# Two conditioned layers with mLSTM and convolution branches, prompt and sample tokens

A Trainium2 kernel in Tile, and a series of changes to it. Each change is traced through the code, then its result is given.

The kernel runs `L` = 2 layers over `T` = 520 token columns, with the 1024 features held as 8 groups of 128 partitions. The weights and activations that `dense` takes are split into a high and a low `F32R` part, and it adds three matmuls per feature group into a PSUM tile that an `evac` callback reads out. The conditioning vectors come in six chunks: `ada_mul` multiplies a loaded weight chunk and copies the result to `asb`, and the `tail` closure it returns writes four columns of `mod` and, for chunks 2 and 3, four columns of `sa`. The large activations and the chunk weights share the tags `xc`, `q`, `k`, `v`, `u`, `hh` and `hl` of the pool `big`, so a later tile of a tag takes over the bytes of an earlier one. The framework derives all waits from the reads and writes that the code traces.

## The inputs

The reference program's inputs, by name, type and shape:

~~~text
x_prompt: float32 [1, 512, 1024]
x_sample: float32 [8, 1, 1024]
c_prompt: float32 [1, 1024]
c_sample: float32 [8, 1024]
state_mlstm_C: float32 [2, 8, 4, 256, 256]
state_mlstm_n: float32 [2, 8, 4, 256]
state_mlstm_m: float32 [2, 8, 4]
state_mlstm_conv: float32 [2, 8, 3, 1024]
state_conv: float32 [2, 8, 30, 1024]
w_ada: float32 [2, 1024, 3072]
b_ada: float32 [2, 3072]
norm_w: float32 [2, 1024]
w_in: float32 [2, 1024, 7168]
mconv_w: float32 [2, 4, 1024]
mconv_b: float32 [2, 1024]
w_q: float32 [2, 4, 256, 256]
w_k: float32 [2, 4, 256, 256]
w_v: float32 [2, 4, 256, 256]
w_gate: float32 [2, 3072, 8]
b_gate: float32 [2, 8]
gn_w: float32 [2, 1024]
skip: float32 [2, 1024]
w_br_m: float32 [2, 1024, 1024]
cconv_w: float32 [2, 31, 1024]
cconv_b: float32 [2, 1024]
cln_w: float32 [2, 1024]
cln_b: float32 [2, 1024]
w_br_c: float32 [2, 1024, 1024]
w_out: float32 [2, 1024, 1024]
final_norm_w: float32 [1024]
~~~

## The kernel

This version passes the check below. Parts that the changes do not touch are left out, as marked.

~~~python
from contextlib import ExitStack
import numpy as np
import concourse.bacc as bacc
import concourse.bass as bass
import concourse.tile as tile
from concourse import mybir
from concourse.bass_utils import run_bass_kernel_spmd
from concourse.masks import make_identity
F32 = mybir.dt.float32
F32R = mybir.dt.float32r
I32 = mybir.dt.int32
AF = mybir.ActivationFunctionType
ALU = mybir.AluOpType
AX = mybir.AxisListType
PSUM = bass.MemoryType.PSUM
DRAM = bass.MemoryType.DRAM
L = 2
D = 1024
KT = D // 128
TP = 512
TS = 8
T = TP + TS
HT = T // 2
QT = T // 4
H = 4
DH = 256
# ... lines 27 to 30 left out
EPS = 1e-6
NEG = -1e30
NPAIR = 40
RAWB = 2
S8B = 3
WB = 3
T5B = 4
LOW = 1000
KO = 5
O_BADA = 0
O_NORM = 24
O_WG = 0
O_MCB = O_WG + 192
O_GN = O_MCB + 8
O_SKIP = O_GN + 8
O_CCB = O_SKIP + 8
O_CLW = O_CCB + 8
O_CLB = O_CLW + 8
O_MCW = O_CLB + 8
O_CCW = O_MCW + KT * W4
NV = O_CCW + KT * W31
PR_GAB = 0
PR_XM = 8
PR_ZM = 12
PR_GMB = 16
PR_ZC = 24
PR_GC = 28
PR_BRC = 32
PR_OUT = 36
def build(nc, tc, ctx, ap):
    def pool(name, bufs=1, **kw):
        return ctx.enter_context(tc.tile_pool(name=name, bufs=bufs, **kw))
# ... lines 63 to 71 left out
    ident = const.tile([128, 128], F32, name="ident")
    make_identity(nc, ident)
    sel32 = const.tile([128, 32], F32, name="sel32")
    selt = tmp.tile([128, 32], F32, tag="t520", bufs=T5B, name="selt")
# ... lines 76 to 78 left out
    unused = const.tile([128, 1], F32, name="unused")
    v.tensor_reduce(out=unused, in_=sel32[:, 0:S0], op=ALU.add, axis=AX.X)
    ones = const.tile([128, 128], F32, name="ones")
    v.memset(ones, 1.0)
    selg = const.tile([128, 48], F32, name="selg")
# ... lines 84 to 88 left out
    selr = const.tile([48, 16], F32R, name="selr")
# ... lines 90 to 92 left out
    identr = const.tile([128, 128], F32R, name="identr")
    s.copy(identr, ident)
    mneg0 = tmp.tile([128, 128], F32, tag="t520", bufs=T5B, name="mneg0")
# ... lines 96 to 98 left out
    mneg = const.tile([128, 128], F32R, name="mneg")
    s.copy(mneg, mneg0)
    mk = const.tile([16, TP], F32, name="mk")
# ... lines 102 to 105 left out
    fnw = const.tile([128, KT], F32, name="fnw")
    nc.sync.dma_start(fnw, ap["fnw"])
    zq = const.tile([128, KT * TS * TS + 32], F32, name="zq")
    v.memset(zq, 0.0)
    ur = const.tile([48, TP], F32R, name="ur")
    v.memset(ur.bitcast(F32), 0.0)
    vtok = const.tile([128, V1], F32, name="vtok")
    v.memset(vtok, 1.0)
    def pm(name, tag="m", bufs=3):
        return psp.tile([128, 512], F32, tag=tag, bufs=bufs, name=name)
    HALF = (slice(0, HT), slice(HT, T))
    def t520(name):
        return tmp.tile([128, T], F32, tag="t520", bufs=T5B, name=name)
    def rsqrt(vv, shape, tag):
        yi = sml.tile(shape, I32, tag="yi" + tag, bufs=1, name="yi")
        t = sml.tile(shape, F32, tag="yt" + tag, bufs=1, name="yt")
        y = yi.bitcast(F32)
        v.tensor_scalar(out=yi, in0=vv.bitcast(I32), scalar1=-0.5, scalar2=1597463007.0,
                        op0=ALU.mult, op1=ALU.add)
        for _ in range(3):
            v.tensor_tensor(out=t, in0=y, in1=y, op=ALU.mult)
            v.scalar_tensor_tensor(out=t, in0=t, scalar=-0.5, in1=vv, op0=ALU.mult, op1=ALU.mult)
            v.scalar_tensor_tensor(out=y, in0=t, scalar=1.5, in1=y, op0=ALU.add, op1=ALU.mult)
        return y
    def split_w(src, n, w=1024):
        out = []
        for i in range(n):
            sl = wts.tile([128, w], F32, tag="raw", bufs=RAWB, name="raw")
            nc.sync.dma_start(sl, src[:, i * w:(i + 1) * w])
            hi = wts.tile([128, w], F32R, tag="whi", bufs=WB, name="whi")
            lo = wts.tile([128, w], F32R, tag="wlo", bufs=WB, name="wlo")
            s.copy(hi, sl)
            g.tensor_tensor(out=lo, in0=sl, in1=hi.bitcast(F32), op=ALU.subtract)
            out.append((hi, lo))
        return out
    def dense(w, xh, xl, nk, evac):
        hi, lo = w
        for c in range(2):
            p = pm("pd", "d")
            n = 0
            for k in range(nk):
                ws = slice(k * 128, (k + 1) * 128)
                for a, b in ((hi, xh), (hi, xl), (lo, xh)):
                    mm = te.matmul(p[:, 0:HT], a[:, ws], b[:, k, HALF[c]], start=(n == 0), stop=(n == 3 * nk - 1))
                    n += 1
            evac(HALF[c], p[:, 0:HT])
        return mm
    def col_sums(acc, src, first, last):
        for j in range(4):
            te.matmul(acc[32 * j:32 * j + 32, 0:QT], ones[:, 0:32], src[:, j * QT:(j + 1) * QT],
                      start=first, stop=last)
    def col_bcast(src, name):
        ps = []
        for c in range(2):
            p = pm(name)
            for j in range(2):
                te.matmul(p[:, j * QT:(j + 1) * QT],
                          ident[:, 64 * c + 32 * j:64 * c + 32 * j + 1].to_broadcast([128, 128]), src,
                          start=True, stop=True)
            ps.append(p[:, 0:HT])
        return ps
    def sum_sq(x):
        acc = pm("rms")
        for k in range(KT):
            sq = t520("sq")
            s.activation(sq, x[:, k, :], AF.Square)
            col_sums(acc, sq, k == 0, k == KT - 1)
        return acc
    def rstd_of(acc):
        var = sml.tile([128, QT], F32, tag="var", bufs=1, name="var")
        v.tensor_scalar(out=var, in0=acc[:, 0:QT], scalar1=1.0 / D, scalar2=EPS, op0=ALU.mult, op1=ALU.add)
        return rsqrt(var, [128, QT], "q")
    cT = const.tile([128, KT, 32], F32, name="cT")
    v.memset(cT, 0.0)
    cin = tmp.tile([128, KT, 9], F32, tag="t520", bufs=T5B, name="cin")
    nc.sync.dma_start(cin, ap["cT"])
    s.activation(cT[:, :, 0:9], cin, AF.Silu)
    def dense_pair(w0, w1, xh, xl, evac0, evac1, hook):
        accs = []
        for i, w in enumerate((w0, w1)):
            for c in range(2):
                p = pm("pd", "d") if i == 0 else pm("pd", "cv", 2)
                accs.append((w, c, p, (evac0, evac1)[i]))
        def step(acc, k):
            (hi, lo), c, p, _ = acc
            ws = slice(k * 128, (k + 1) * 128)
            for i, (a, b) in enumerate(((hi, xh), (hi, xl), (lo, xh))):
                te.matmul(p[:, 0:HT], a[:, ws], b[:, k, HALF[c]], start=(k == 0 and i == 0),
                          stop=(k == KT - 1 and i == 2))
        for k in range(KO):
            for acc in accs:
                step(acc, k)
            hook(k)
        for acc in accs:
            for k in range(KO, KT):
                step(acc, k)
            acc[3](HALF[acc[1]], acc[2][:, 0:HT])
    def ada_start(l):
        avec = sml.tile([128, 32], F32, tag="avec", bufs=2, name="avec")
        nc.sync.dma_start(avec, ap["avec"][l])
        mod = sml.tile([128, 24, 9], F32, tag="mod", bufs=2, name="mod")
        sa = sml.tile([128, KT, 9], F32, tag="sa", bufs=2, name="sa")
        return avec, mod, sa
    def ada_load(l, c, tag):
        raw = big.tile([128, 4, 2, 512], F32, tag=tag, name="wada")
        for kp in range(0, 4, 2):
            nc.sync.dma_start(raw[:, kp:kp + 2], ap["w_ada"][l, c, kp:kp + 2].rearrange("a p k c -> p a k c"))
        return raw
    def ada_chunk(l, adas, c, tag, ps=("m", 3)):
        return ada_mul(adas, c, ada_load(l, c, tag), ps)
    def ada_mul(adas, c, raw, ps=("m", 3)):
        vec, mod, sa = adas
        acc = pm("ada", *ps)
        for k in range(KT):
            r = 32 * (k % 4)
            te.matmul(acc[r:r + 32, :], cT[:, k, :], raw[:, k // 2, k % 2, :], start=(k < 4), stop=(k >= 4))
        asb = t520("asb")
        s.copy(asb[:, 0:512], acc)
        def tail():
            pt = pm("adat", *ps)
            ks = slice(c * 4, c * 4 + 4)
            for i in range(4):
                te.matmul(pt[:, i * 9:i * 9 + 9], asb[:, i * 128:(i + 1) * 128], sel32[:, 0:9], start=True, stop=True)
            v.tensor_tensor(out=mod[:, ks, :], in0=pt[:, 0:36].rearrange("p (m r) -> p m r", r=9),
                            in1=vec[:, O_BADA + c * 4:O_BADA + c * 4 + 4].unsqueeze(2).to_broadcast([128, 4, 9]),
                            op=ALU.add)
            if c in (2, 3):
                o = (c - 2) * 4
                v.scalar_tensor_tensor(out=sa[:, o:o + 4, :], in0=mod[:, ks, :], scalar=1.0,
                                       in1=vec[:, O_NORM + o:O_NORM + o + 4].unsqueeze(2).to_broadcast([128, 4, 9]),
                                       op0=ALU.add, op1=ALU.mult)
        return tail
    def pcol(vec, o, k):
        return vec[:, o + k:o + k + 1]
    def split_act(hi, lo, src, eng=None):
        s.copy(hi, src)
        (eng or v).tensor_tensor(out=lo, in0=src, in1=hi.bitcast(F32), op=ALU.subtract)
    x = big.tile([128, KT, T], F32, tag="xc", name="x")
    for k in range(0, KT, 2):
        nc.sync.dma_start(x[:, k:k + 2], ap["x"][:, k:k + 2])
    acc = sum_sq(x)
    x_src = ap["x"]
    adas = ada_start(0)
    for l in range(L):
        avec, mod, sa = adas
        if l == 0:
            raws = [ada_load(l, 2, "q"), ada_load(l, 0, "v")]
        w01 = split_w(ap["wst"][l, PR_GAB], 2)
        rb = col_bcast(rstd_of(acc), "rb")
        if l == 0:
            raws += [ada_load(l, 3, "k"), ada_load(l, 1, "q")]
            for k in range(KT):
                for c in range(2):
                    v.tensor_tensor(out=x[:, k, HALF[c]], in0=x[:, k, HALF[c]], in1=rb[c], op=ALU.mult)
            for i in range(2):
                ada_mul(adas, 2 - 2 * i, raws[i], ("d", 3))()
        hh = big.tile([128, KT, T], F32R, tag="hh", name="hh")
        hl = big.tile([128, KT, T], F32R, tag="hl", name="hl")
        def norm_in(k):
            t = t520("hx")
            if l == 0:
                s.activation(hh[:, k, 0:TP], x[:, k, 0:TP], AF.Identity, scale=sa[:, k, 0:1], bias=mod[:, k, 0:1])
                v.tensor_scalar(out=t[:, 0:TP], in0=x[:, k, 0:TP], scalar1=sa[:, k, 0:1], scalar2=mod[:, k, 0:1],
                                op0=ALU.mult, op1=ALU.add)
                v.tensor_tensor(out=hl[:, k, 0:TP], in0=t[:, 0:TP], in1=hh.bitcast(F32)[:, k, 0:TP], op=ALU.subtract)
            else:
                for c in range(2):
                    v.scalar_tensor_tensor(out=t[:, HALF[c]], in0=x[:, k, HALF[c]], scalar=sa[:, k, 0:1], in1=rb[c],
                                           op0=ALU.mult, op1=ALU.mult)
                s.activation(hh[:, k, 0:TP], t[:, 0:TP], AF.Identity, bias=mod[:, k, 0:1])
                v.scalar_tensor_tensor(out=hl[:, k, 0:TP], in0=t[:, 0:TP], scalar=mod[:, k, 0:1],
                                       in1=hh.bitcast(F32)[:, k, 0:TP], op0=ALU.add, op1=ALU.subtract)
            if k % 4 == 0:
                ks = slice(k, k + 4)
                hs = sml.tile([128, 4, TS], F32, tag="hs", bufs=2, name="hs")
                v.tensor_tensor(out=hs, in0=x[:, ks, TP:T], in1=sa[:, ks, 1:9], op=ALU.mult)
                if l:
                    v.tensor_tensor(out=hs, in0=hs, in1=rb[1][:, HT - TS:HT].unsqueeze(1).to_broadcast([128, 4, TS]),
                                    op=ALU.mult)
                v.tensor_tensor(out=hs, in0=hs, in1=mod[:, ks, 1:9], op=ALU.add)
                split_act(hh[:, ks, TP:T], hl[:, ks, TP:T], hs)
        def hook(k):
            if l == 0 and k == 1:
                raws.append(ada_mul(adas, 3, raws[2], ("d", 3)))
            if l == 0 and k == 3:
                raws.pop()()
                ada_mul(adas, 1, raws[3])()
                for k in range(4, KT):
                    norm_in(k)
        for k in range(KT if l else 4):
            norm_in(k)
        filler = []
        def fill(n):
            with tc.high_priority(offset=-LOW):
                for _ in range(min(n, len(filler))):
                    filler.pop(0)()
        vec = sml.tile([128, NV], F32, tag="vec", bufs=1, name="vec")
        nc.sync.dma_start(vec, ap["vec"][l])
        rows = sml.tile([48, 9], F32, tag="rows", bufs=1, name="rows")
        nc.sync.dma_start(rows, ap["rows"][l])
        u = None
        utail = sml.tile([128, KT, W31 - 1], F32, tag="utail", name="utail")
        def conv31_sample(k):
            us = sml.tile([128, W31, TS], F32, tag="us", bufs=2, name="us")
            nc.sync.dma_start(us[:, 0:W31 - 1], ap["conv"][l, k])
            v.tensor_copy(us[:, W31 - 1], u[:, k, TP:T])
            nc.sync.dma_start(ap["o_conv_s"][l, k], us[:, 1:W31])
            pr = tmp.tile([128, W31, TS], F32, tag="t520", bufs=T5B, name="upr")
            cw = vec[:, O_CCW + k * W31:O_CCW + (k + 1) * W31]
            v.tensor_tensor(out=pr, in0=us, in1=cw.unsqueeze(2).to_broadcast([128, W31, TS]), op=ALU.mult)
            v.tensor_reduce(out=u[:, k, TP:T], in_=pr.rearrange("p w b -> p b w"), op=ALU.add, axis=AX.X)
            v.tensor_scalar(out=u[:, k, TP:T], in0=u[:, k, TP:T], scalar1=pcol(vec, O_CCB, k), scalar2=None,
                            op0=ALU.add)
        def conv31_tasks(k):
            acc = []
            def wcol(sft):
                o = O_CCW + k * W31 + W31 - 1 - sft
                return vec[:, o:o + 1]
            def first():
                acc.extend(psp.tile([128, TP], F32, tag="cv", bufs=2, name="cv") for _ in range(2))
                v.tensor_scalar(out=acc[0], in0=u[:, k, 0:TP], scalar1=wcol(0), scalar2=pcol(vec, O_CCB, k),
                                op0=ALU.mult, op1=ALU.add)
            def second():
                v.memset(acc[1][:, 0:2], 0.0)
                v.tensor_scalar(out=acc[1][:, 2:TP], in0=u[:, k, 0:TP - 2], scalar1=wcol(2), scalar2=None,
                                op0=ALU.mult)
            def tap(a, sft):
                v.scalar_tensor_tensor(out=acc[a][:, sft:TP], in0=u[:, k, 0:TP - sft], scalar=wcol(sft),
                                       in1=acc[a][:, sft:TP], op0=ALU.mult, op1=ALU.add)
            def last():
                o = t520("co")
                v.scalar_tensor_tensor(out=o[:, 1:TP], in0=u[:, k, 0:TP - 1], scalar=wcol(1),
                                       in1=acc[1][:, 1:TP], op0=ALU.mult, op1=ALU.add)
                v.tensor_copy(u[:, k, 0:1], acc[0][:, 0:1])
                v.tensor_tensor(out=u[:, k, 1:TP], in0=acc[0][:, 1:TP], in1=o[:, 1:TP], op=ALU.add)
            return [first, second] + [lambda sft=sft: tap(1 - sft % 2, sft) for sft in range(3, W31)] + [last]
        def gab(k, raw=False, w=None):
            wb, wa = w or split_w(ap["wst"][l, PR_GAB + k], 2)
            sg = t520("sg")
            def evb(c, p):
                if raw:
                    s.copy(sg[:, c], p)
                else:
                    s.activation(sg[:, c], p, AF.Sigmoid)
            def eva(c, p):
                v.tensor_tensor(out=u[:, k, c], in0=p, in1=sg[:, c], op=ALU.mult)
            mm = None
            if w:
                dense_pair(wb, wa, hh, hl, evb, eva, hook)
            else:
                dense(wb, hh, hl, KT, evb)
                if raw:
                    s.activation(sg, sg, AF.Sigmoid)
                mm = dense(wa, hh, hl, KT, eva)
            g.tensor_copy(utail[:, k, :], u[:, k, TP - W31 + 1:TP])
            conv31_sample(k)
            filler.extend(conv31_tasks(k))
            if k == KT - 1:
                nc.sync.dma_start(ap["o_conv_p"][l], utail)
            return mm
        mtail = sml.tile([128, KT, W4 - 1], F32, tag="mtail", name="mtail")
        def proj(w, src, dst, h, sc):
            for m in range(2):
                wm = tuple(a[:, m * 256:(m + 1) * 256] for a in w)
                if sc is None:
                    dense(wm, src[:, 0], src[:, 1], 2, lambda c, p: s.copy(dst[:, 2 * h + m, c], p))
                else:
                    dense(wm, src[:, 0], src[:, 1], 2,
                          lambda c, p: s.activation(dst[:, 2 * h + m, c], p, AF.Copy, scale=sc))
        def do_xm(h):
            ws = split_w(ap["wst"][l, PR_XM + h], 2)
            xm = s8.tile([128, 2, T], F32, tag="s4", bufs=2, name="xm")
            xms = s8.tile([128, 2, 2, T], F32R, tag="s8", bufs=S8B, name="xms")
            acs = sml.tile([128, 2, TS], F32, tag="acs", bufs=2, name="acs")
            for j in range(2):
                k = 2 * h + j
                def ev(c, p):
                    s.copy(xm[:, j, c], p)
                    s.copy(xms[:, 0, j, c], p)
                dense(ws[j], hh, hl, KT, ev)
                v.tensor_tensor(out=xms[:, 1, j], in0=xm[:, j], in1=xms.bitcast(F32)[:, 0, j], op=ALU.subtract)
                g.tensor_copy(mtail[:, k, :], xm[:, j, TP - W4 + 1:TP])
                cw = O_MCW + k * W4
                ac = pm("ac")
                s.activation(ac, xm[:, j, 0:TP], AF.Copy, scale=vec[:, cw + 3:cw + 4])
                for sft in range(1, W4):
                    v.scalar_tensor_tensor(out=ac[:, sft:TP], in0=xm[:, j, 0:TP - sft],
                                           scalar=vec[:, cw + 3 - sft:cw + 4 - sft], in1=ac[:, sft:TP],
                                           op0=ALU.mult, op1=ALU.add)
                s.activation(xc[:, k, 0:TP], ac, AF.Silu, bias=pcol(vec, O_MCB, k))
            xw = sml.tile([128, 2, W4, TS], F32, tag="xw", bufs=2, name="xw")
            nc.sync.dma_start(xw[:, :, 0:W4 - 1], ap["mconv"][l, h])
            v.tensor_copy(xw[:, :, W4 - 1], xm[:, :, TP:T])
            nc.sync.dma_start(ap["o_mconv_s"][l, h], xw[:, :, 1:W4])
            xp = sml.tile([128, 2, W4, TS], F32, tag="xp", bufs=2, name="xp")
            cw = vec[:, O_MCW + 2 * h * W4:O_MCW + (2 * h + 2) * W4].rearrange("p (j w) -> p j w", j=2)
            v.tensor_tensor(out=xp, in0=xw, in1=cw.unsqueeze(3).to_broadcast([128, 2, W4, TS]), op=ALU.mult)
            v.tensor_reduce(out=acs, in_=xp.rearrange("p j w b -> p j b w"), op=ALU.add, axis=AX.X)
            for j in range(2):
                s.activation(xc[:, 2 * h + j, TP:T], acs[:, j], AF.Silu, bias=pcol(vec, O_MCB, 2 * h + j))
            return xms
        def do_v(h, xms):
            proj(split_w(ap["wqkv"][l, h][:, 1024:1536], 1, 512)[0], xms, vv, h, None)
        def do_qk(h):
            w = split_w(ap["wqkv"][l, h][:, 0:1024], 1)[0]
            xcs = s8.tile([128, 2, 2, T], F32R, tag="s8", bufs=S8B, name="xcs")
            for j in range(2):
                k = 2 * h + j
                s.copy(xcs[:, 0, j], xc[:, k, :])
                v.tensor_tensor(out=xcs[:, 1, j], in0=xc[:, k, :], in1=xcs.bitcast(F32)[:, 0, j], op=ALU.subtract)
                g.tensor_scalar(out=xc[:, k, :], in0=xc[:, k, :], scalar1=pcol(vec, O_SKIP, k), scalar2=1.0,
                                op0=ALU.mult, op1=ALU.mult)
            proj(tuple(a[:, 0:512] for a in w), xcs, q, h, None)
            proj(tuple(a[:, 512:1024] for a in w), xcs, kk, h, DH ** -0.5)
        u = big.tile([128, KT, T], F32, tag="u", name="u")
        gab(0, w=w01)
        if l == 0:
            gtails = [ada_chunk(l, adas, 4, "v"), ada_chunk(l, adas, 5, "k")]
        for tail in gtails:
            tail()
        xc = big.tile([128, KT, T], F32, tag="xc", name="xc")
        q = big.tile([128, KT, T], F32, tag="q", name="q")
        kk = big.tile([128, KT, T], F32, tag="k", name="kk")
        vv = big.tile([128, KT, T], F32, tag="v", name="vv")
        xms = {0: do_xm(0)}
        for h in range(H):
            if h + 1 < H:
                xms[h + 1] = do_xm(h + 1)
            else:
                gab(1)
            fill(10)
            do_v(h, xms.pop(h))
            do_qk(h)
            fill(8)
        nc.sync.dma_start(ap["o_mconv_p"][l], mtail)
        gsb = t520("gsb")
        g4 = s8.tile([48, 4, T], F32, tag="s8", bufs=S8B, name="g4")
        gif, ge, gw, logf = (g4[:, i, :] for i in range(4))
        sxt = s8.tile([48, 2 * T], F32, tag="s4", bufs=2, name="sxt")
# ... lines 445 to 448 left out
        srcs = [(t, k) for t in range(3) for k in range(KT)]
        for c in HALF:
            pg = pm("pg")
            for r in range(6):
                for j in range(4):
                    t, k = srcs[r * 4 + j]
                    o = O_WG + (t * 8 + k) * 8
                    te.matmul(pg[32 * j:32 * j + 32, 0:HT], vec[:, o:o + 32], (q, kk, vv)[t][:, k, c],
                              start=(r == 0), stop=(r == 5))
            s.copy(gsb[:, c], pg[:, 0:HT])
# ... lines 459 to 482 left out
        lms = sml.tile([16, TS], F32, name="lms")
        mn = sml.tile([16, TS], F32, name="mn")
# ... lines 485 to 487 left out
        sx = sml.tile([16, 3, TS], F32, name="sx")
# ... lines 489 to 500 left out
        stT = sml.tile([128, 4, 48], F32, name="stT")
        v.tensor_copy(stT, pt[:, 0:192].rearrange("p (b r) -> p b r", b=4))
        en = sml.tile([128, 4, 4], F32, name="en")
# ... lines 504 to 509 left out
        bc = sml.tile([128, 2, 4, TS], F32, name="bc")
        v.tensor_copy(bc, psc[:, 0:256].rearrange("p (a h c) -> p a h c", a=2, h=4)[:, :, :, S0:32])
        sp = sml.tile([128, 3], F32, name="sp")
# ... lines 513 to 519 left out
        prod = tmp.tile([128, KT, 32], F32, tag="t520", bufs=T5B, name="prod")
# ... lines 521 to 526 left out
        qk = sml.tile([128, 1], F32, name="qk")
        v.tensor_copy(qk, pv_[:, 256:257])
        vsc = dr.tile([TS, H, V1], F32, name="vsc", tag="vsc", bufs=2)
# ... lines 530 to 534 left out
        wsk = sml.tile([128, H, 2, TS], F32, name="wsk")
        v.tensor_tensor(out=wsk, in0=kk[:, :, TP:T].rearrange("p (h j) b -> p h j b", h=H),
                        in1=bc[:, 1].unsqueeze(2).to_broadcast([128, H, 2, TS]), op=ALU.mult)
        qc = sml.tile([128, V1], F32, name="qc")
        def sample(b):
            cb = s8.tile([128, KT, V1], F32, tag="s8", bufs=S8B, name="cb")
            nc.sync.dma_start(cb, ap["C0"][l, b])
            vb = s8.tile([128, H, V1], F32, tag="s4", bufs=2, name="vb")
# ... lines 543 to 562 left out
        NG = 4 * H + 1
        hvs = [kk[:, 2 * h:2 * h + 2, :].rearrange("p a c -> p (a c)")[:, 0:4 * V1].rearrange(
            "p (a c) -> p a c", a=4) for h in range(H)]
        mv = sml.tile([128, NG, 2], F32, name="mv")
        dn = sml.tile([128, NG], F32, name="dn")
        scl = sml.tile([128, 2, NG], F32, name="scl")
        def stats(o, src, enx):
            n = src.shape[1]
            for a in range(n):
                bs = sml.tile([128, 6], F32, tag="bst", bufs=2, name="bst")
                v.bn_stats(bs, src[:, a, 0:DH])
                v.bn_aggr(mv[:, o + a], bs)
            den = src[:, :, DH]
            v.scalar_tensor_tensor(out=dn[:, o:o + n], in0=den, scalar=-1.0, in1=enx, op0=ALU.mult, op1=ALU.max)
            v.tensor_tensor(out=dn[:, o:o + n], in0=dn[:, o:o + n], in1=den, op=ALU.max)
        def norm_scales():
            v.tensor_scalar(out=dn, in0=dn, scalar1=1e21, scalar2=EPS ** 0.5, op0=ALU.min, op1=ALU.mult)
            v.tensor_tensor(out=dn, in0=dn, in1=dn, op=ALU.mult)
            v.tensor_tensor(out=dn, in0=dn, in1=mv[:, :, 1], op=ALU.add)
            y = rsqrt(dn, [128, NG], "g")
            v.tensor_copy(scl[:, 0], y)
            v.scalar_tensor_tensor(out=scl[:, 1], in0=mv[:, :, 0], scalar=-1.0, in1=y, op0=ALU.mult, op1=ALU.mult)
        def normalise(o, src):
            for a in range(src.shape[1]):
                g.tensor_scalar(out=src[:, a, 0:DH], in0=src[:, a, 0:DH], scalar1=scl[:, 0, o + a:o + a + 1],
                                scalar2=scl[:, 1, o + a:o + a + 1], op0=ALU.mult, op1=ALU.add)
        NB = [TP - 128 * i for i in range(4)]
        OB = [0, 512, 896, 1152]
        def mlstm(h):
            v1 = tmp.tile([128, 4, V1], F32, tag="v1", bufs=1, name="v1")
            g.memset(v1[:, :, DH:V1], 1.0)
            P = tmp.tile([128, 1280], F32, tag="P", bufs=1, name="P")
            ws = sml.tile([128, 4], F32, tag="wsl", bufs=2, name="wsl")
# ... lines 596 to 610 left out
            def tok_major(src, a):
                p = pm("ptok")
                for b in range(2):
                    for j in range(2):
                        o = (b * 2 + j) * 128
                        t0 = (2 * a + b) * 128
                        te.transpose(p[:, o:o + 128], src[:, 2 * h + j, t0:t0 + 128], ident)
                return p
# ... lines 619 to 622 left out
            for a in range(2):
                p = tok_major(kk, a)
                kt = tmp.tile([128, 2, DH], F32, tag="t520", bufs=T5B, name="kw")
# ... lines 626 to 636 left out
            for j in range(2):
# ... lines 638 to 641 left out
                cf = tmp.tile([128, V1], F32, tag="t520", bufs=T5B, name="cf")
# ... lines 643 to 645 left out
        def mlstm_out(h):
            hv = hvs[h]
            for j in range(2):
                pt = pm("pth")
                for a in range(4):
                    te.transpose(pt[:, a * 128:(a + 1) * 128], hv[:, a, j * 128:(j + 1) * 128], ident)
                xs = xc[:, 2 * h + j, 0:TP]
                v.scalar_tensor_tensor(out=xs, in0=pt, scalar=pcol(vec, O_GN, 2 * h + j), in1=xs,
                                       op0=ALU.mult, op1=ALU.add)
# ... lines 655 to 661 left out
        s1 = sml.tile([128, 1], F32, name="s1")
        v.tensor_tensor(out=s1, in0=sp[:, 1:2], in1=qk, op=ALU.mult)
        nt = tmp.tile([128, V1], F32, tag="t520", bufs=T5B, name="nt")
# ... lines 665 to 673 left out
        hsm = sml.tile([128, H, 2, TS], F32, name="hsm")
# ... lines 675 to 688 left out
        hmh = big.tile([128, KT, T], F32R, tag="q", name="hmh")
        hml = big.tile([128, KT, T], F32R, tag="k", name="hml")
        for m0 in range(0, KT, 2):
            ws = split_w(ap["wst"][l, PR_ZM + m0 // 2], 2)
            for j in range(2):
                m = m0 + j
                sz = t520("sz")
                dense(ws[j], hh, hl, KT, lambda c, p: s.activation(sz[:, c], p, AF.Silu))
                v.tensor_tensor(out=xc[:, m, :], in0=xc[:, m, :], in1=sz, op=ALU.mult)
                split_act(hmh[:, m, :], hml[:, m, :], xc[:, m, :])
                fill(10)
        def layer_norm():
            acc = pm("lnm")
            for k in range(KT):
                col_sums(acc, u[:, k, :], k == 0, k == KT - 1)
            mean = sml.tile([128, QT], F32, tag="mean", bufs=1, name="mean")
            v.tensor_scalar(out=mean, in0=acc[:, 0:QT], scalar1=1.0 / D, scalar2=None, op0=ALU.mult)
            mb = col_bcast(mean, "mb")
            acc = pm("lnv")
            for k in range(KT):
                for c in range(2):
                    v.tensor_tensor(out=u[:, k, HALF[c]], in0=u[:, k, HALF[c]], in1=mb[c], op=ALU.subtract)
                sq = t520("lsq")
                s.activation(sq, u[:, k, :], AF.Square)
                col_sums(acc, sq, k == 0, k == KT - 1)
            rb = col_bcast(rstd_of(acc), "lrb")
            for k in range(KT):
                for c in range(2):
                    v.scalar_tensor_tensor(out=u[:, k, HALF[c]], in0=u[:, k, HALF[c]], scalar=pcol(vec, O_CLW, k),
                                           in1=rb[c], op0=ALU.mult, op1=ALU.mult)
                s.activation(u[:, k, :], u[:, k, :], AF.Silu, bias=pcol(vec, O_CLB, k))
        mrg = big.tile([128, KT, T], F32, tag="v", name="mrg")
        for m in range(KT):
            wg, wb = split_w(ap["wst"][l, PR_GMB + m], 2)
            sg = t520("sgm")
            dense(wg, hh, hl, KT, lambda c, p: s.activation(sg[:, c], p, AF.Sigmoid))
            dense(wb, hmh, hml, KT,
                  lambda c, p: v.tensor_tensor(out=mrg[:, m, c], in0=p, in1=sg[:, c], op=ALU.mult))
            fill(16)
        sgc = big.tile([128, KT, T], F32, tag="k", name="sgc")
        for m0 in range(0, KT, 2):
            ws = split_w(ap["wst"][l, PR_GC + m0 // 2], 2)
            for j in range(2):
                mm = dense(ws[j], hh, hl, KT, lambda c, p: s.activation(sgc[:, m0 + j, c], p, AF.Sigmoid))
            fill(16)
            if m0 == 2:
                fill(1000)
                with tc.issue_after(mm.ins):
                    layer_norm()
        zh = big.tile([128, KT, T], F32R, tag="xc", name="zh")
        zl = big.tile([128, KT, T], F32R, tag="q", name="zl")
        for m0 in range(0, KT, 2):
            ws = split_w(ap["wst"][l, PR_ZC + m0 // 2], 2)
            for j in range(2):
                m = m0 + j
                sz = t520("szc")
                dense(ws[j], hh, hl, KT, lambda c, p: s.activation(sz[:, c], p, AF.Silu))
                v.tensor_tensor(out=u[:, m, :], in0=u[:, m, :], in1=sz, op=ALU.mult)
                split_act(zh[:, m, :], zl[:, m, :], u[:, m, :])
        mh = big.tile([128, KT, T], F32R, tag="hh", name="mh")
        ml = big.tile([128, KT, T], F32R, tag="hl", name="ml")
        for m0 in range(0, KT, 2):
            ws = split_w(ap["wst"][l, PR_BRC + m0 // 2], 2)
            for j in range(2):
                m = m0 + j
                t = t520("yc")
                dense(ws[j], zh, zl, KT,
                      lambda c, p: v.tensor_tensor(out=t[:, c], in0=p, in1=sgc[:, m, c], op=ALU.mult))
                v.tensor_tensor(out=mrg[:, m, :], in0=mrg[:, m, :], in1=t, op=ALU.add)
                split_act(mh[:, m, :], ml[:, m, :], mrg[:, m, :])
        x = big.tile([128, KT, T], F32, tag="xc", name="xr")
        if l + 1 < L:
            xd = dr.tile([128, KT, T], F32, name="xd")
            adas = ada_start(l + 1)
        acc = pm("rmsn")
        for m0 in range(0, KT, 2):
            ws = split_w(ap["wst"][l, PR_OUT + m0 // 2], 2)
            for j in range(2):
                m = m0 + j
                xo = t520("xo")
                nc.sync.dma_start(xo, x_src[:, m, :])
                gate = mod[:, 16 + m, 0:1]
                ts_ = sml.tile([128, TS], F32, tag="ots", bufs=2, name="ots")
                def ev(c, p):
                    n = HT if c is HALF[0] else HT - TS
                    v.scalar_tensor_tensor(out=x[:, m, c.start:c.start + n], in0=p[:, 0:n], scalar=gate,
                                           in1=xo[:, c.start:c.start + n], op0=ALU.mult, op1=ALU.add)
                    if n < HT:
                        v.tensor_tensor(out=ts_, in0=p[:, n:HT], in1=mod[:, 16 + m, 1:9], op=ALU.mult)
                        v.tensor_tensor(out=x[:, m, TP:T], in0=ts_, in1=xo[:, TP:T], op=ALU.add)
                dense(ws[j], mh, ml, KT, ev)
                if l + 1 < L:
                    nc.sync.dma_start(xd[:, m, :], x[:, m, :])
                sq = t520("sqo")
                s.activation(sq, x[:, m, :], AF.Square)
                col_sums(acc, sq, m == 0, m == KT - 1)
            if l + 1 < L and m0 in (4, 6):
                tail()
            if l + 1 < L and m0 in (2, 4):
                tail = ada_chunk(l + 1, adas, *((2, "q"), (3, "v"))[m0 // 4])
        if l + 1 < L:
            tails = [ada_chunk(l + 1, adas, 0, "k"), ada_chunk(l + 1, adas, 1, "u")]
            for tail in tails:
                tail()
            gtails = [ada_chunk(l + 1, adas, 4, "q"), ada_chunk(l + 1, adas, 5, "v")]
            x_src = xd
    rb = col_bcast(rstd_of(acc), "frb")
    for k in range(KT):
        for c in range(2):
            v.scalar_tensor_tensor(out=x[:, k, HALF[c]], in0=x[:, k, HALF[c]], scalar=fnw[:, k:k + 1], in1=rb[c],
                                   op0=ALU.mult, op1=ALU.mult)
        nc.sync.dma_start(ap["o_y"][:, k, :], x[:, k, :])
OUTS = {
    "o_y": (128, KT, T),
# ... lines 803 to 811 left out
def lay_out(i):
    i = {k: np.asarray(a) for k, a in i.items()}
    c = np.ascontiguousarray
    def feat(a):
        return c(np.moveaxis(a.reshape(a.shape[:-1] + (KT, 128)), -1, 0))
    def vecs(a):
        return np.moveaxis(a.reshape(L, -1, 128), 2, 1)
    def blocks(w):
        n = w.shape[2] // 128
        return np.transpose(w.reshape(L, KT, 128, n, 128), (0, 3, 2, 1, 4)).reshape(L, n, 128, 1024)
    x = np.concatenate([i["x_prompt"][0], i["x_sample"][:, 0]], axis=0)
    cc = np.concatenate([i["c_prompt"], i["c_sample"]], axis=0)
# ... lines 824 to 826 left out
    def inter(a, b):
        return np.stack([a, b], axis=2).reshape(L, 16, 128, 1024)
# ... lines 829 to 836 left out
    def taps(a, w):
        return np.transpose(a.reshape(L, w, KT, 128), (0, 3, 2, 1)).reshape(L, 128, KT * w)
# ... lines 839 to 843 left out
    rows[:, 0:16, 0] = np.tile(i["b_gate"][:, 0:4], (1, 4))
    rows[:, 32:48, 0] = np.tile(i["b_gate"][:, 4:8], (1, 4))
    rows[:, 0:16, 1:9] = np.tile(np.swapaxes(i["state_mlstm_m"], 1, 2), (1, 4, 1))
# ... lines 847 to 854 left out
def take_out(r):
    y = np.transpose(r["o_y"], (2, 1, 0)).reshape(T, D)
    cp = np.swapaxes(r["o_C_p"], 2, 3).reshape(L, 1, H, DH, V1)
    cs = np.transpose(r["o_C_s"].reshape(L, TS, 128, H, 2, V1), (0, 1, 3, 4, 2, 5)).reshape(L, TS, H, DH, V1)
    mcp = np.transpose(r["o_mconv_p"], (0, 3, 2, 1)).reshape(L, 1, W4 - 1, D)
    ccp = np.transpose(r["o_conv_p"], (0, 3, 2, 1)).reshape(L, 1, W31 - 1, D)
    mcs = np.transpose(r["o_mconv_s"], (0, 5, 4, 1, 3, 2)).reshape(L, TS, W4 - 1, D)
    ccs = np.transpose(r["o_conv_s"], (0, 4, 3, 1, 2)).reshape(L, TS, W31 - 1, D)
    outs = (y[None, 0:TP], y[TP:T, None],
            cp[..., 0:DH], cp[..., DH], r["o_m_p"].reshape(L, 1, H), mcp, ccp,
            cs[..., 0:DH], cs[..., DH], np.swapaxes(r["o_m_s"], 1, 2), mcs, ccs)
    return tuple(np.ascontiguousarray(o) for o in outs)
def kernel(**inputs):
    arrays = lay_out(inputs)
    nc = bacc.Bacc("TRN2", target_bir_lowering=False, num_devices=1, dynamic_dma_scratch_size=1024)
    ap = {n: nc.dram_tensor(n, a.shape, mybir.dt.from_np(a.dtype), kind="ExternalInput").ap()
          for n, a in arrays.items()}
    for n, shape in OUTS.items():
        ap[n] = nc.dram_tensor(n, shape, F32, kind="ExternalOutput").ap()
    with tile.TileContext(nc, schedule_with_timeline_sim=True) as tc, ExitStack() as ctx:
        build(nc, tc, ctx, ap)
    r = run_bass_kernel_spmd(nc, [arrays], core_ids=[0])
    return take_out(r.results[0])
~~~

## The check

Each version is built for the chip and then run in the instruction-level simulator with its race detector on. The run must end, and the outputs must be finite and agree with the reference within bounds. A version can fail by a data race (a PSUM bank conflict among them), a semaphore race, a deadlock, NaN or inf, wrong values, a read of memory that it has not written, or a refusal by the build. The simulator fills memory that was never written with NaN and refuses most reads of bytes that still belong to an earlier tile. Tile gives a tile its slot at its first write; tiles of one tag take their slots in the order in which the code first writes them, while other ready work may be reordered; a deadlock over slots is found when the kernel is built.

## Change 1, to the kernel above

~~~diff
--- before.py
+++ after.py
@@ -206,10 +206,14 @@
         mod = sml.tile([128, 24, 9], F32, tag="mod", bufs=2, name="mod")
         sa = sml.tile([128, KT, 9], F32, tag="sa", bufs=2, name="sa")
         return avec, mod, sa
+    def ada_tile(tag):
+        return big.tile([128, 4, 2, 512], F32, tag=tag, name="wada")
+    def ada_half(l, c, raw, kp, eng=nc.sync):
+        eng.dma_start(raw[:, kp:kp + 2], ap["w_ada"][l, c, kp:kp + 2].rearrange("a p k c -> p a k c"))
     def ada_load(l, c, tag):
-        raw = big.tile([128, 4, 2, 512], F32, tag=tag, name="wada")
+        raw = ada_tile(tag)
         for kp in range(0, 4, 2):
-            nc.sync.dma_start(raw[:, kp:kp + 2], ap["w_ada"][l, c, kp:kp + 2].rearrange("a p k c -> p a k c"))
+            ada_half(l, c, raw, kp)
         return raw
     def ada_chunk(l, adas, c, tag, ps=("m", 3)):
         return ada_mul(adas, c, ada_load(l, c, tag), ps)
@@ -421,6 +425,8 @@
         gab(0, w=w01)
         if l == 0:
             gtails = [ada_chunk(l, adas, 4, "v"), ada_chunk(l, adas, 5, "k")]
+        else:
+            gtails.append(ada_mul(adas, *raws.pop(0)))
         for tail in gtails:
             tail()
         xc = big.tile([128, KT, T], F32, tag="xc", name="xc")
@@ -718,6 +724,9 @@
                                            in1=rb[c], op0=ALU.mult, op1=ALU.mult)
                 s.activation(u[:, k, :], u[:, k, :], AF.Silu, bias=pcol(vec, O_CLB, k))
         mrg = big.tile([128, KT, T], F32, tag="v", name="mrg")
+        if l + 1 < L:
+            adas = ada_start(l + 1)
+            tail = ada_chunk(l + 1, adas, 2, "xc")
         for m in range(KT):
             wg, wb = split_w(ap["wst"][l, PR_GMB + m], 2)
             sg = t520("sgm")
@@ -726,6 +735,9 @@
                   lambda c, p: v.tensor_tensor(out=mrg[:, m, c], in0=p, in1=sg[:, c], op=ALU.mult))
             fill(16)
         sgc = big.tile([128, KT, T], F32, tag="k", name="sgc")
+        if l + 1 < L:
+            tail()
+            tail = ada_chunk(l + 1, adas, 3, "q")
         for m0 in range(0, KT, 2):
             ws = split_w(ap["wst"][l, PR_GC + m0 // 2], 2)
             for j in range(2):
@@ -735,6 +747,8 @@
                 fill(1000)
                 with tc.issue_after(mm.ins):
                     layer_norm()
+        if l + 1 < L:
+            tail()
         zh = big.tile([128, KT, T], F32R, tag="xc", name="zh")
         zl = big.tile([128, KT, T], F32R, tag="q", name="zl")
         for m0 in range(0, KT, 2):
@@ -745,6 +759,8 @@
                 dense(ws[j], hh, hl, KT, lambda c, p: s.activation(sz[:, c], p, AF.Silu))
                 v.tensor_tensor(out=u[:, m, :], in0=u[:, m, :], in1=sz, op=ALU.mult)
                 split_act(zh[:, m, :], zl[:, m, :], u[:, m, :])
+        if l + 1 < L:
+            raws = [(0, ada_load(l + 1, 0, "u"))]
         mh = big.tile([128, KT, T], F32R, tag="hh", name="mh")
         ml = big.tile([128, KT, T], F32R, tag="hl", name="ml")
         for m0 in range(0, KT, 2):
@@ -759,7 +775,6 @@
         x = big.tile([128, KT, T], F32, tag="xc", name="xr")
         if l + 1 < L:
             xd = dr.tile([128, KT, T], F32, name="xd")
-            adas = ada_start(l + 1)
         acc = pm("rmsn")
         for m0 in range(0, KT, 2):
             ws = split_w(ap["wst"][l, PR_OUT + m0 // 2], 2)
@@ -776,21 +791,22 @@
                     if n < HT:
                         v.tensor_tensor(out=ts_, in0=p[:, n:HT], in1=mod[:, 16 + m, 1:9], op=ALU.mult)
                         v.tensor_tensor(out=x[:, m, TP:T], in0=ts_, in1=xo[:, TP:T], op=ALU.add)
-                dense(ws[j], mh, ml, KT, ev)
-                if l + 1 < L:
-                    nc.sync.dma_start(xd[:, m, :], x[:, m, :])
+                mm = dense(ws[j], mh, ml, KT, ev)
                 sq = t520("sqo")
                 s.activation(sq, x[:, m, :], AF.Square)
                 col_sums(acc, sq, m == 0, m == KT - 1)
-            if l + 1 < L and m0 in (4, 6):
-                tail()
-            if l + 1 < L and m0 in (2, 4):
-                tail = ada_chunk(l + 1, adas, *((2, "q"), (3, "v"))[m0 // 4])
+                if l + 1 < L:
+                    if m in (0, 2, 4):
+                        raws.append(((1, 4, 5)[m // 2], ada_tile("qkv"[m // 2])))
+                    if m < 6:
+                        v.tensor_copy(raws[-1][1][:, m % 2 * 2, 0, 0:1], x[:, m, T - 1:T])
+                        ada_half(l + 1, *raws[-1], m % 2 * 2, s)
+                    s.dma_start(xd[:, m, :], x[:, m, :])
         if l + 1 < L:
-            tails = [ada_chunk(l + 1, adas, 0, "k"), ada_chunk(l + 1, adas, 1, "u")]
-            for tail in tails:
-                tail()
-            gtails = [ada_chunk(l + 1, adas, 4, "q"), ada_chunk(l + 1, adas, 5, "v")]
+            with tc.issue_after(mm.ins):
+                for tail in [ada_mul(adas, *raws.pop(0)) for _ in range(2)]:
+                    tail()
+                gtails = [ada_mul(adas, *raws.pop(0))]
             x_src = xd
     rb = col_bcast(rstd_of(acc), "frb")
     for k in range(KT):
~~~

The change starts the next layer's ada vectors earlier, spreads its weight chunks over slots of `big` from just ahead of the `mrg` loop to inside the output loop, and leaves the chunk 5 multiply to the next layer. Two things are to be checked: whether each `wada` tile takes a slot whose earlier tile has no later reader, and whether each `raws.pop(0)` pairs its chunk number with a fully loaded tile.

Chunk 2 goes to `xc`, whose tile is last read by `split_act(hmh[:, m, :], hml[:, m, :], xc[:, m, :])`, ahead of `mrg`. Chunk 3 goes to `q`, where `hmh` is last read in the `mrg` loop. Chunk 0 goes to `u` after the `PR_ZC` loop, the last user of `u`. Chunks 1, 4 and 5 take `q`, `k` and `v`, where `zl`, `sgc` and `mrg` are last read in the `PR_BRC` loop. Layer 1 writes `u`, `q`, `kk` and `vv` only after the multiplies of chunks 0, 1, 4 and 5. No slot passes on under a reader. The `asb` kept across the `mrg` or the `sgc` loop holds one of the four `t520` slots, and the other three serve `sg`, `co` and `lsq`, none of which is kept past its own step.

`raws` starts with chunk 0 and gains 1, 4 and 5 at `m` = 0, 2 and 4. The index `m % 2 * 2` loads half 0 at even and half 2 at odd `m`, so three tiles are full after `m` = 5. The one-column `v.tensor_copy` lies inside that half, and the DMA that overwrites it is ordered after it.

The pops give 0, 1 and 4 in layer 0 and 5 in layer 1, all with `ada_start(l + 1)` tiles. With the two `tail()` calls for chunks 2 and 3, every column read is written.

Verdict: it passes the check.

Result: the version passed the check.

## Change 2, to the kernel above

~~~diff
--- before.py
+++ after.py
@@ -206,10 +206,14 @@
         mod = sml.tile([128, 24, 9], F32, tag="mod", bufs=2, name="mod")
         sa = sml.tile([128, KT, 9], F32, tag="sa", bufs=2, name="sa")
         return avec, mod, sa
+    def ada_tile(tag):
+        return big.tile([128, 4, 2, 512], F32, tag=tag, name="wada")
+    def ada_half(l, c, raw, kp):
+        nc.sync.dma_start(raw[:, kp:kp + 2], ap["w_ada"][l, c, kp:kp + 2].rearrange("a p k c -> p a k c"))
     def ada_load(l, c, tag):
-        raw = big.tile([128, 4, 2, 512], F32, tag=tag, name="wada")
+        raw = ada_tile(tag)
         for kp in range(0, 4, 2):
-            nc.sync.dma_start(raw[:, kp:kp + 2], ap["w_ada"][l, c, kp:kp + 2].rearrange("a p k c -> p a k c"))
+            ada_half(l, c, raw, kp)
         return raw
     def ada_chunk(l, adas, c, tag, ps=("m", 3)):
         return ada_mul(adas, c, ada_load(l, c, tag), ps)
@@ -421,6 +425,8 @@
         gab(0, w=w01)
         if l == 0:
             gtails = [ada_chunk(l, adas, 4, "v"), ada_chunk(l, adas, 5, "k")]
+        else:
+            gtails.append(ada_mul(adas, *raws.pop(0)))
         for tail in gtails:
             tail()
         xc = big.tile([128, KT, T], F32, tag="xc", name="xc")
@@ -760,6 +766,7 @@
         if l + 1 < L:
             xd = dr.tile([128, KT, T], F32, name="xd")
             adas = ada_start(l + 1)
+            raws = [(2, ada_load(l + 1, 2, "u"))]
         acc = pm("rmsn")
         for m0 in range(0, KT, 2):
             ws = split_w(ap["wst"][l, PR_OUT + m0 // 2], 2)
@@ -776,21 +783,25 @@
                     if n < HT:
                         v.tensor_tensor(out=ts_, in0=p[:, n:HT], in1=mod[:, 16 + m, 1:9], op=ALU.mult)
                         v.tensor_tensor(out=x[:, m, TP:T], in0=ts_, in1=xo[:, TP:T], op=ALU.add)
-                dense(ws[j], mh, ml, KT, ev)
+                mm = dense(ws[j], mh, ml, KT, ev)
                 if l + 1 < L:
+                    if m % 2 == 0:
+                        raws.append(((3, 0, 1, 4)[m // 2], ada_tile("qkvu"[m // 2])))
+                    with tc.issue_after(mm.ins):
+                        ada_half(l + 1, *raws[-1], m % 2 * 2)
                     nc.sync.dma_start(xd[:, m, :], x[:, m, :])
                 sq = t520("sqo")
                 s.activation(sq, x[:, m, :], AF.Square)
                 col_sums(acc, sq, m == 0, m == KT - 1)
-            if l + 1 < L and m0 in (4, 6):
+            if l + 1 < L and m0 < 4:
+                tail = ada_mul(adas, *raws.pop(0))
+            if l + 1 < L and 0 < m0 < 6:
                 tail()
-            if l + 1 < L and m0 in (2, 4):
-                tail = ada_chunk(l + 1, adas, *((2, "q"), (3, "v"))[m0 // 4])
         if l + 1 < L:
-            tails = [ada_chunk(l + 1, adas, 0, "k"), ada_chunk(l + 1, adas, 1, "u")]
-            for tail in tails:
+            for tail in [ada_mul(adas, *raws.pop(0)) for _ in range(2)]:
                 tail()
-            gtails = [ada_chunk(l + 1, adas, 4, "q"), ada_chunk(l + 1, adas, 5, "v")]
+            raws.append((5, ada_load(l + 1, 5, "q")))
+            gtails = [ada_mul(adas, *raws.pop(0))]
             x_src = xd
     rb = col_bcast(rstd_of(acc), "frb")
     for k in range(KT):
~~~

The change prefetches the next layer's ada weight halves inside the output loop through `raws`, and rearranges where `ada_mul` and its returned `tail` are called. Two things are to be checked: whether each tile in `raws` is loaded and multiplied before its slot passes to a later tile, and whether every closure bound to `tail` runs once before the name is bound again.

`raws` starts with chunk 2 in `u`. At `m` = 0, 2, 4 and 6 it gains chunks 3, 0, 1 and 4 in `q`, `k`, `v` and `u`, and each pair of `m` loads halves 0 and 2. Chunk 2 is multiplied at `m0` = 0, before `u` passes to chunk 4. Chunk 3 is multiplied at `m0` = 2, before `q` passes to chunk 5. Chunks 0, 1 and 4 follow the loop, and 5 is popped in layer 1. The tiles are in order.

At `m0` = 0, `tail = ada_mul(adas, *raws.pop(0))` binds chunk 2's closure, and `0 < m0 < 6` is false, so it is not called. At `m0` = 2 the name is bound to chunk 3's closure first, and `tail()` then runs that one. At `m0` = 4 `tail()` runs chunk 3's closure again and rewrites the same values. Chunk 2's closure is lost.

Only `c` = 2 gives `o` = 0, so nothing writes `sa[:, 0:4]` of the next layer. Layer 1 unpacks this `sa`, and `norm_in(0)` reads `scalar=sa[:, k, 0:1]` from a column that was never written.

Verdict: it reads memory that it has not written, or goes out of bounds.

Result: the version read memory that it had not written, or went out of bounds.

~~~text
RuntimeError: Attempt to read data for sbuf tensor sa_6746 (id: 521) accessed memory that's uninitialized
~~~

## Change 3, to the kernel above

~~~diff
--- before.py
+++ after.py
@@ -141,7 +141,7 @@
     def dense(w, xh, xl, nk, evac):
         hi, lo = w
         for c in range(2):
-            p = pm("pd", "d")
+            p = psp.tile([128, 512], F32, tag="d", bufs=3, name="pd")
             n = 0
             for k in range(nk):
                 ws = slice(k * 128, (k + 1) * 128)
@@ -180,7 +180,7 @@
     cin = tmp.tile([128, KT, 9], F32, tag="t520", bufs=T5B, name="cin")
     nc.sync.dma_start(cin, ap["cT"])
     s.activation(cT[:, :, 0:9], cin, AF.Silu)
-    def dense_pair(w0, w1, xh, xl, evac0, evac1, hook):
+    def dense_pair(w0, w1, xh, xl, evac0, evac1):
         accs = []
         for i, w in enumerate((w0, w1)):
             for c in range(2):
@@ -195,7 +195,6 @@
         for k in range(KO):
             for acc in accs:
                 step(acc, k)
-            hook(k)
         for acc in accs:
             for k in range(KO, KT):
                 step(acc, k)
@@ -206,15 +205,11 @@
         mod = sml.tile([128, 24, 9], F32, tag="mod", bufs=2, name="mod")
         sa = sml.tile([128, KT, 9], F32, tag="sa", bufs=2, name="sa")
         return avec, mod, sa
-    def ada_load(l, c, tag):
+    def ada_chunk(l, adas, c, tag, ps=("m", 3)):
+        vec, mod, sa = adas
         raw = big.tile([128, 4, 2, 512], F32, tag=tag, name="wada")
         for kp in range(0, 4, 2):
             nc.sync.dma_start(raw[:, kp:kp + 2], ap["w_ada"][l, c, kp:kp + 2].rearrange("a p k c -> p a k c"))
-        return raw
-    def ada_chunk(l, adas, c, tag, ps=("m", 3)):
-        return ada_mul(adas, c, ada_load(l, c, tag), ps)
-    def ada_mul(adas, c, raw, ps=("m", 3)):
-        vec, mod, sa = adas
         acc = pm("ada", *ps)
         for k in range(KT):
             r = 32 * (k % 4)
@@ -249,19 +244,24 @@
     for l in range(L):
         avec, mod, sa = adas
         if l == 0:
-            raws = [ada_load(l, 2, "q"), ada_load(l, 0, "v")]
-        w01 = split_w(ap["wst"][l, PR_GAB], 2)
+            tails = [ada_chunk(l, adas, 2, "q", ("d", 3)), ada_chunk(l, adas, 0, "v", ("d", 3))]
+            for tail in tails:
+                tail()
+            w01 = split_w(ap["wst"][l, PR_GAB], 2)
+            tails = [ada_chunk(l, adas, 3, "k", ("m", 3)), ada_chunk(l, adas, 1, "u", ("m", 3))]
         rb = col_bcast(rstd_of(acc), "rb")
         if l == 0:
-            raws += [ada_load(l, 3, "k"), ada_load(l, 1, "q")]
             for k in range(KT):
                 for c in range(2):
                     v.tensor_tensor(out=x[:, k, HALF[c]], in0=x[:, k, HALF[c]], in1=rb[c], op=ALU.mult)
-            for i in range(2):
-                ada_mul(adas, 2 - 2 * i, raws[i], ("d", 3))()
+        else:
+            w01 = split_w(ap["wst"][l, PR_GAB], 2)
         hh = big.tile([128, KT, T], F32R, tag="hh", name="hh")
         hl = big.tile([128, KT, T], F32R, tag="hl", name="hl")
-        def norm_in(k):
+        for k in range(KT):
+            if l == 0 and k == 4:
+                for tail in tails:
+                    tail()
             t = t520("hx")
             if l == 0:
                 s.activation(hh[:, k, 0:TP], x[:, k, 0:TP], AF.Identity, scale=sa[:, k, 0:1], bias=mod[:, k, 0:1])
@@ -284,16 +284,6 @@
                                     op=ALU.mult)
                 v.tensor_tensor(out=hs, in0=hs, in1=mod[:, ks, 1:9], op=ALU.add)
                 split_act(hh[:, ks, TP:T], hl[:, ks, TP:T], hs)
-        def hook(k):
-            if l == 0 and k == 1:
-                raws.append(ada_mul(adas, 3, raws[2], ("d", 3)))
-            if l == 0 and k == 3:
-                raws.pop()()
-                ada_mul(adas, 1, raws[3])()
-                for k in range(4, KT):
-                    norm_in(k)
-        for k in range(KT if l else 4):
-            norm_in(k)
         filler = []
         def fill(n):
             with tc.high_priority(offset=-LOW):
@@ -351,7 +341,7 @@
                 v.tensor_tensor(out=u[:, k, c], in0=p, in1=sg[:, c], op=ALU.mult)
             mm = None
             if w:
-                dense_pair(wb, wa, hh, hl, evb, eva, hook)
+                dense_pair(wb, wa, hh, hl, evb, eva)
             else:
                 dense(wb, hh, hl, KT, evb)
                 if raw:
@@ -420,7 +410,7 @@
         u = big.tile([128, KT, T], F32, tag="u", name="u")
         gab(0, w=w01)
         if l == 0:
-            gtails = [ada_chunk(l, adas, 4, "v"), ada_chunk(l, adas, 5, "k")]
+            gtails = [ada_chunk(l, adas, 4, "q"), ada_chunk(l, adas, 5, "k")]
         for tail in gtails:
             tail()
         xc = big.tile([128, KT, T], F32, tag="xc", name="xc")
~~~

The change removes `hook`, `norm_in`, `ada_load` and `ada_mul`, runs the first layer's ada chunks 0 to 3 before and within a plain normalisation loop, and spells out the tile call in `dense`. Two things are to be checked: whether `sa` and `mod` columns are written before each `k` reads them, and whether the `asb` and PSUM tiles held by pending `tails` leave slots for the work between.

In layer 0 the first `tails` list holds chunks 2 and 0 and is called at once, which writes `sa[:, 0:4]` and `mod[:, 0:4]`. Iterations 0 to 3 read only those columns, the `hs` block at `k` = 0 included. The second list, chunks 3 and 1, is called at the top of `k == 4` and writes columns 4 to 7 of both. For layer 1, `m0` = 4 calls chunk 2's closure before binding chunk 3's, `m0` = 6 calls that one, and chunks 0 and 1 follow. Each column is written before its read.

The two pending `asb` tiles hold 2 of the `T5B` = 4 slots, and each iteration needs one `hx`. The closures keep no PSUM: `s.copy(asb[:, 0:512], acc)` frees each `ada` accumulator and `rstd_of` frees the sum, so the two `rb` tiles fit in the 3 slots of `m`. The first list uses `d` before any `dense`.

Chunk 1 in `u` is multiplied before `eva` writes `u`. All 8 groups of `hh` and `hl` are written ahead of `dense_pair`, so it needs no `hook`.

Verdict: it passes the check.

Result: the version passed the check.

## Change 4, on top of change 1

~~~diff
--- before.py
+++ after.py
@@ -724,9 +724,6 @@
                                            in1=rb[c], op0=ALU.mult, op1=ALU.mult)
                 s.activation(u[:, k, :], u[:, k, :], AF.Silu, bias=pcol(vec, O_CLB, k))
         mrg = big.tile([128, KT, T], F32, tag="v", name="mrg")
-        if l + 1 < L:
-            adas = ada_start(l + 1)
-            tail = ada_chunk(l + 1, adas, 2, "xc")
         for m in range(KT):
             wg, wb = split_w(ap["wst"][l, PR_GMB + m], 2)
             sg = t520("sgm")
@@ -735,9 +732,6 @@
                   lambda c, p: v.tensor_tensor(out=mrg[:, m, c], in0=p, in1=sg[:, c], op=ALU.mult))
             fill(16)
         sgc = big.tile([128, KT, T], F32, tag="k", name="sgc")
-        if l + 1 < L:
-            tail()
-            tail = ada_chunk(l + 1, adas, 3, "q")
         for m0 in range(0, KT, 2):
             ws = split_w(ap["wst"][l, PR_GC + m0 // 2], 2)
             for j in range(2):
~~~

The change deletes `ada_start(l + 1)` and the chunk 2 and chunk 3 calls around the `mrg` and `sgc` loops, keeping the `tail()` after the `sgc` loop. Two things are to be checked: whether that `tail()` names a closure whose `asb` still owns its slot, and whether `adas` holds the next layer's tiles, with all of `sa` written, when that layer reads them.

In layer 0 the last statement to bind `tail` ahead of the kept call is `for tail in gtails:`, after `gab(0, w=w01)`. Its list is chunks 4 and 5, so the name is chunk 5's closure of layer 0. A tile is released only after all its accessors, so that `asb` keeps one of four `t520` slots until this second reading. The call adds the same terms and rewrites `mod[:, 20:24]` with the values already there, which does no damage.

The only remaining assignment is `adas = ada_start(0)`. `raws` carries chunks 0, 1, 4 and 5 of layer 1's weights, and `ada_mul(adas, *raws.pop(0))` adds layer 0's `avec` bias to them and writes into layer 0's `mod`. Chunks 2 and 3 of layer 1 are never loaded.

Layer 1 then unpacks `avec, mod, sa = adas`. Every column was written in layer 0, so no read is unwritten and all stays finite. But `norm_in` scales by layer 0's `sa`, and shifts and gates carry layer 0's bias. Layer 1's states and the final `x` are wrong.

Verdict: it gives wrong values.

Result: the version gave wrong values.

~~~text
output 0 (1, 512, 1024): relative error 4.754e-01 (under 2e-2 is asked for); farthest at (0, 292, 300): -300.0965576171875 for 23.567733764648438
output 1 (8, 1, 1024): relative error 3.423e-01 (under 2e-2 is asked for); farthest at (7, 0, 298): 32.307586669921875 for -114.00921630859375
output 2 (2, 1, 4, 256, 256): relative error 3.907e-01 (under 2e-2 is asked for); farthest at (1, 0, 1, 120, 70): -0.21044008433818817 for 0.309502512216568
output 3 (2, 1, 4, 256): relative error 1.837e-01 (under 2e-2 is asked for); farthest at (1, 0, 1, 221): -0.081705741584301 for -0.31316447257995605
output 4 (2, 1, 4): relative error 1.118e-01 (under 2e-2 is asked for); farthest at (1, 0, 2): 1.357155442237854 for 1.5954831838607788
[cut]
~~~

## Change 5, on top of change 3

This one passes the check and is taken as given; later changes start from it.

~~~diff
--- before.py
+++ after.py
@@ -141,7 +141,7 @@
     def dense(w, xh, xl, nk, evac):
         hi, lo = w
         for c in range(2):
-            p = psp.tile([128, 512], F32, tag="d", bufs=3, name="pd")
+            p = pm("pd", "d")
             n = 0
             for k in range(nk):
                 ws = slice(k * 128, (k + 1) * 128)
~~~

## Change 6, on top of change 5

~~~diff
--- before.py
+++ after.py
@@ -259,31 +259,18 @@
         hh = big.tile([128, KT, T], F32R, tag="hh", name="hh")
         hl = big.tile([128, KT, T], F32R, tag="hl", name="hl")
         for k in range(KT):
-            if l == 0 and k == 4:
-                for tail in tails:
-                    tail()
             t = t520("hx")
-            if l == 0:
-                s.activation(hh[:, k, 0:TP], x[:, k, 0:TP], AF.Identity, scale=sa[:, k, 0:1], bias=mod[:, k, 0:1])
-                v.tensor_scalar(out=t[:, 0:TP], in0=x[:, k, 0:TP], scalar1=sa[:, k, 0:1], scalar2=mod[:, k, 0:1],
-                                op0=ALU.mult, op1=ALU.add)
-                v.tensor_tensor(out=hl[:, k, 0:TP], in0=t[:, 0:TP], in1=hh.bitcast(F32)[:, k, 0:TP], op=ALU.subtract)
-            else:
-                for c in range(2):
-                    v.scalar_tensor_tensor(out=t[:, HALF[c]], in0=x[:, k, HALF[c]], scalar=sa[:, k, 0:1], in1=rb[c],
-                                           op0=ALU.mult, op1=ALU.mult)
-                s.activation(hh[:, k, 0:TP], t[:, 0:TP], AF.Identity, bias=mod[:, k, 0:1])
-                v.scalar_tensor_tensor(out=hl[:, k, 0:TP], in0=t[:, 0:TP], scalar=mod[:, k, 0:1],
-                                       in1=hh.bitcast(F32)[:, k, 0:TP], op0=ALU.add, op1=ALU.subtract)
-            if k % 4 == 0:
-                ks = slice(k, k + 4)
-                hs = sml.tile([128, 4, TS], F32, tag="hs", bufs=2, name="hs")
-                v.tensor_tensor(out=hs, in0=x[:, ks, TP:T], in1=sa[:, ks, 1:9], op=ALU.mult)
-                if l:
-                    v.tensor_tensor(out=hs, in0=hs, in1=rb[1][:, HT - TS:HT].unsqueeze(1).to_broadcast([128, 4, TS]),
-                                    op=ALU.mult)
-                v.tensor_tensor(out=hs, in0=hs, in1=mod[:, ks, 1:9], op=ALU.add)
-                split_act(hh[:, ks, TP:T], hl[:, ks, TP:T], hs)
+            for c in range(2):
+                v.scalar_tensor_tensor(out=t[:, HALF[c]], in0=x[:, k, HALF[c]], scalar=sa[:, k, 0:1], in1=rb[c],
+                                       op0=ALU.mult, op1=ALU.mult)
+            s.activation(hh[:, k, 0:TP], t[:, 0:TP], AF.Identity, bias=mod[:, k, 0:1])
+            v.scalar_tensor_tensor(out=hl[:, k, 0:TP], in0=t[:, 0:TP], scalar=mod[:, k, 0:1],
+                                   in1=hh.bitcast(F32)[:, k, 0:TP], op0=ALU.add, op1=ALU.subtract)
+        hs = tmp.tile([128, KT, TS], F32, tag="t520", bufs=T5B, name="hs")
+        v.tensor_tensor(out=hs, in0=x[:, :, TP:T], in1=sa[:, :, 1:9], op=ALU.mult)
+        v.tensor_tensor(out=hs, in0=hs, in1=rb[1][:, HT - TS:HT].unsqueeze(1).to_broadcast([128, KT, TS]), op=ALU.mult)
+        v.tensor_tensor(out=hs, in0=hs, in1=mod[:, 0:8, 1:9], op=ALU.add)
+        split_act(hh[:, :, TP:T], hl[:, :, TP:T], hs)
         filler = []
         def fill(n):
             with tc.high_priority(offset=-LOW):
~~~

The change uses one normalisation path, scaling by `rb` inside the loop, for both layers, drops the calls of `tails` at `k == 4`, and handles all sample columns in one `hs` tile. Two things are to be checked: whether `x` is multiplied by `rb` exactly once in each layer, and whether all columns of `sa` and `mod` that the loop reads have been written.

In layer 0 the block ahead of the loop still runs `v.tensor_tensor(out=x[:, k, HALF[c]], in0=x[:, k, HALF[c]], in1=rb[c], op=ALU.mult)` for all 8 groups. The loop now multiplies by `rb[c]` again, and so does `hs`. Layer 0 is therefore scaled twice and layer 1, whose `x` is not scaled beforehand, once. This is a fault, but it only changes values, which are compared after the run has ended.

Layer 0's first `tails` list, chunks 2 and 0, is called at once and writes `sa[:, 0:4]` and `mod[:, 0:4]`. The second list, chunks 3 and 1, had its only call in the deleted `if l == 0 and k == 4:` block. The name `tails` is next used when the end of the layer rebinds it, so neither closure runs, and `sa[:, 4:8]` and `mod[:, 4:8]` stay unwritten.

At `k` = 4 the `v.scalar_tensor_tensor` into `t` takes `scalar=sa[:, k, 0:1]`, and `hs` takes `sa[:, :, 1:9]`. In both chains `sa` is read ahead of `mod`. The run stops on a read of layer 0's `sa` before any value is compared.

Verdict: it reads memory that it has not written, or goes out of bounds.

Result: the version read memory that it had not written, or went out of bounds.

~~~text
RuntimeError: Attempt to read data for sbuf tensor sa_182 (id: 34) accessed memory that's uninitialized
~~~
